# A change to a kernel

A Trainium2 kernel in raw Bass. Each change is traced through the code before it is run; then its result is given, and at the end why.

## The inputs

From the reference program:

~~~python
D_MODEL = 1024
BATCH = 1
SEQ = 256
DEPTH = 2
D_FF = 2816
GDN_HEADS = 8
GDN_DK = 128
GDN_DV = 128
CONV_K = 4
CHUNK = 64
MLA_HEADS = 8
Q_LORA = 384
KV_LORA = 256
QK_NOPE = 128
QK_ROPE = 64
V_HEAD = 128
ROPE_THETA = 10000.0
Q_BLOCK = 128
EPS = 1e-6
N_MOD = 9
GDN_QK = GDN_HEADS * GDN_DK
GDN_V = GDN_HEADS * GDN_DV
GDN_CONV_C = 2 * GDN_QK + GDN_V
MLA_QK = QK_NOPE + QK_ROPE
IN_SIZES = (GDN_CONV_C, GDN_V, GDN_HEADS, GDN_HEADS, Q_LORA, KV_LORA, QK_ROPE, D_MODEL, D_MODEL)
N_IN = GDN_CONV_C + GDN_V + 2 * GDN_HEADS + Q_LORA + KV_LORA + QK_ROPE + 2 * D_MODEL
GRID_W = 64
CTX_LEN = 256
N_MIXERS = 3
SSD_D_INNER = 2 * D_MODEL
SSD_HEAD_DIM = 64
SSD_N_HEADS = SSD_D_INNER // SSD_HEAD_DIM
SSD_N_GROUPS = 4
SSD_D_STATE = 128
SSD_CONV_W = 5
SSD_CHUNK = 128
SSD_GN = SSD_N_GROUPS * SSD_D_STATE
SSD_CONV_DIM = SSD_D_INNER + 2 * SSD_GN
SSD_IN_DIM = SSD_D_INNER + SSD_CONV_DIM + 2 * SSD_N_HEADS
POOL_WINDOWS = (2, 4, 8, 16)
POOL_GROUPS = 4
HY_ORDER = 2
def setup_inputs(seed=0):
    out = dict(first_inputs(seed))
    for name, value in second_inputs(seed + 1).items():
        if name != "x":
            out[name + "_2"] = value
    return out
def setup_inputs(seed=0):
    import zlib
    import numpy as np
    out = dict(_drawn_inputs(seed))
    spreads = {}
    factors = {'ada_b': 2.724,
     'mla_q_lat_gain': 8.0,
     'mla_kv_lat_gain': 4.514,
     'mla_q_norm': 8.0,
     'mla_k_norm': 8.0,
     'ctx_2': 3.927,
     'c_ctx_2': 3.368,
     'ssd_conv_b_2': 8.0,
     'ssd_d_2': 6.351,
     'ssd_norm_g_2': 13.66,
     'pool_b_2': 33.154,
     'pool_scale_2': 7.406}
    for name, (base, spread) in spreads.items():
        noise = np.random.default_rng([zlib.crc32(name.encode()), seed]).standard_normal(out[name].shape)
        drawn = base * np.exp(spread * noise) if base else spread * noise
        out[name] = __import__('jax').numpy.asarray(drawn.astype(out[name].dtype))
    for name, factor in factors.items():
        out[name] = (out[name] * factor).astype(out[name].dtype)
    return out
~~~

## The kernel

This version passes the check below. Parts that the changes do not touch are left out, as marked.

~~~python
import math
from contextlib import ExitStack
import numpy as np
import concourse.bass as bass
from concourse import mybir
from concourse.alu_op_type import AluOpType as ALU
ACT = mybir.ActivationFunctionType
F32, F32R, I32 = mybir.dt.float32, mybir.dt.float32r, mybir.dt.int32
AX = mybir.AxisListType
P = 128
T = 256
D = 1024
KD = D // P
FT = 2816 // P
EPS = 1e-6
N_MOD = 9
DEPTH = 2
UNIT = 8
SLOTS = 8
# ... lines 20 to 26 stand in the diff
LEVELS = 5
HALF = P // 2
PAIRS = GROUP // 2
MERGES = PAIRS * (LEVELS + 1)
GROWN = PAIRS * (LEVELS + 2)
NEG = -1.0e30
SH = 32
ROWS = 2 * SH
N_X, N_BC = 16, 4
SW_RING = 6
Z_BANKS = (4, 7)
TINY = 1.0e-30
Q_TILES, K_TILES = 8, 8
LAT_Q, LAT_KV = 3, 2
ROPE = 64
ATTN_AHEAD = 3
SCALE = 192.0 ** -0.5
CONST = {}
_at = 0
for _name, _n in (
    ("ident", P), ("ones", P), ("eps", 1), ("neg", 3 * P), ("first_t", HALF), ("eye", HALF), ("masks", LEVELS * HALF), ("rot", P),
    ("attn", 3 * P), ("inv_freq", 1), ("row", 31), ("row_0", 31), ("row_1", 31), ("half_0", 1), ("half_1", 1), ("q_scale", 1), ("lat_scale", 1), ("pick2", ROWS),
):
    CONST[_name] = (_at, _n)
    _at += _n
N_CONST = _at
N_FIRST = sum(CONST["eps"])
PAR1 = {}
_at = 0
for _name, _n in (
    ("ada_b", N_MOD * KD), ("gain", 3 * KD), ("conv", 24 * 4), ("out_gain", 1), ("lat_gain", 5),
    ("q_norm", 2), ("k_norm", 2), ("a_log", 1), ("dt_bias", 1),
):
    PAR1[_name] = (_at, _n)
    _at += _n
N_PAR1 = _at
PAR2 = {}
_at = 0
for _name, _n in (
    ("ada_b", N_MOD * KD), ("gain", 3 * KD), ("conv", 24 * 5), ("conv_b", 24), ("d_skip", 16), ("norm_g", 16),
    ("a_log", 1), ("dt_bias", 1), ("pool_b", KD), ("pool_scale", KD), ("final_g", KD),
):
    PAR2[_name] = (_at, _n)
    _at += _n
N_PAR2 = _at
WINDOWS = (2, 4, 8, 16)
GRID_W = 64
def constants():
# ... lines 75 to 134 left out
    for at, v in parts:
        c[at : at + v.shape[0], 0] = v
    return c
def first_mix_units(w_in, q_up, kv_up, branch_a, branch_b, w_out):
    at = np.cumsum([0, 3072, 1024, 8, 8, 384, 256, 64, 1024, 1024])
    part = [w_in[:, a:b] for a, b in zip(at[:-1], at[1:])]
    qkv, z, b_raw, a_raw, q_lat, kv_lat, k_pe, gate_a, gate_b = part
    pad = lambda n: np.zeros((D, n), np.float32)
    ba = np.concatenate([b_raw, pad(24), a_raw, pad(88)], 1)
    proj = np.concatenate([qkv, ba, q_lat, kv_lat, k_pe, k_pe, z], 1)
    out = [by_tile(proj)]
    q = q_up.reshape(384, HEADS, 192)
    q = np.concatenate([q[:, :, :P].reshape(384, -1), q[:, :, P:].reshape(384, -1)], 1)
    q = tiles(np.concatenate([q, np.zeros((P, q.shape[1]), np.float32)], 0))
    out.append(q.transpose(1, 0, 2, 3).reshape(6, 8, P, P).transpose(0, 2, 1, 3))
    kv = kv_up.reshape(256, HEADS, 256)
    k = tiles(kv[:, :, :P].reshape(256, -1)).transpose(1, 0, 2, 3).reshape(2, 8, P, P)
    out.append(k.transpose(0, 2, 1, 3))
    out.append(by_row(kv[:, :, P:].reshape(256, -1)))
    gate_b, branch_a, branch_b = by_tile(gate_b), by_tile(branch_a), by_tile(branch_b)
    kinds = dict(a=branch_a, b=branch_b, g=gate_b)
    gates = np.stack([kinds[kind][m] for kind, m in GATE_UNITS])
    out += [by_tile(gate_a), gates, by_tile(w_out)]
    return out
EARLY_A = 4
GATE_UNITS = [("a", _m) for _m in range(EARLY_A)] + [("g", 0), ("g", 1)]
for _m in range(KD):
    GATE_UNITS += [("a", _m)] * (_m >= EARLY_A) + [("b", _m)] + ([("g", _m + 2)] if _m + 2 < KD else [])
def y_steps(kind, m):
    done = [unit for unit in GATE_UNITS if unit[0] != "g"]
    return done.index((kind, m)) + 1
def ssd_in_units(w_in, context):
    xbc = w_in[:, 2048:5120][:, : (20 if context else 24) * P]
    dt = np.concatenate([w_in[:, 5120:5184], np.zeros((D, P - 64), np.float32)], 1)
    xs, bc = xbc[:, : N_X * P], xbc[:, N_X * P :]
    return [by_tile(np.concatenate([bc, dt, xs], 1))]
def ssd_out_units(w_in, w_out):
    out = tiles(w_out).reshape(4, 4, 4, 2, P, P).transpose(0, 2, 3, 1, 4, 5).reshape(KD * 2, UNIT, P, P)
    return [by_tile(w_in[:, :2048]), out.transpose(0, 2, 1, 3)]
def pool_units(w):
    w = w.reshape(4, 2, P, 2, P).transpose(0, 3, 1, 2, 4)
    return [w.reshape(2, UNIT, P, P).transpose(0, 2, 1, 3)]
def ada_tiles(w):
    return w.T.reshape(-1, P, D)
class Stage:
    def __init__(self, kind, block, layer, n=0, on_ctx=False, n_conv=0, vec=0, n_vec=3, ada0=0, ada_n=0,
                 gate_add=0.0, gate_scale=None, what=None, ada_units=ADA_UNITS, late_gate=False):
        self.kind, self.block, self.layer = kind, block, layer
        self.n = n
        self.on_ctx = on_ctx
        self.n_conv = n_conv
        self.vec, self.ada0, self.ada_n = vec, ada0, ada_n
        self.n_vec = n_vec
        self.gate_add, self.gate_scale = gate_add, gate_scale
        self.what = what
        self.ada_units = ada_units
# ... lines 191 to 197 stand in the diff
        if self.block == 1:
            at, n = PAR1[name]
            return p.par1[:, self.layer, at : at + n]
        at, n = PAR2[name]
        return p.par2[:, self.layer, at : at + n]
    def at(self, name):
        return self.base.get(name, 0)
UNITS = {"ffn": 2 * FT + FT, "project": 39, "up": 10, "attn": KD, "gates": 32, "mix": N_X, "ssd_out": N_X, "pool": 2}
def units_of(st):
# ... lines 207 to 212 stand in the diff
    if kind == "prep":
        n = dict(mod_prep=st.n_vec)
# ... lines 215 to 221 stand in the diff
        n = dict(proj_out=39, conv_step=2 * 24, conv_done=24, act_done=24, sq_done=16, sums_done=1,
                 inv_step=2, inv_ready=2, o_root=2, len_row=16, normed=16, conv_pad=4,
                 gdn_step=4, rows_ready=3, cols_ready=1, gate_fn=6, cols_done=1)
    if kind == "gdn":
        n = dict(gdn_step=2 * PAIRS, cols_ready=1, exp_cum=1, rows_done=8,
                 kb_ready=8, exponent_ready=16, row_exp=8, decay_ready=8, pairs_done=8, pairs_used=16, sq_done=8,
                 inv_grown=2 * GROWN, turned_done=8, turned_used=8, first_turned=2 * PAIRS, conv_pad=1,
                 first_both=4 * PAIRS, lp_done=2 * MERGES, lq_done=2 * MERGES, new_ready=2 * MERGES, wu_done=8,
                 v0_ready=8, state_done=8, state_ready=8, v1_done=8, v1_ready=8, o_done=8,
                 out_ready=8, sums_done=1, inv_step=2, o_inv=1, o_sq=8, o_root=2, len_row=8, o_gated=8, oa_ready=8)
    if kind == "up":
        n = dict(lat_sq=6, up_out=20, up_summed=20, up_sq=20, lat_sum=1, lat_ready=5, lat_var=2,
                 lat_root=1, lat_rows=2, lat_scaled=5, lat_rounded=5, rope_in=5, rope_out=5, rope_step=10, rope_turned=5,
                 rinv_rows=2, values_out=4, head_var=4, cols_done=1, cols_ready=2)
    if kind == "attn":
        n = dict(head_rinv=8, head_normed=8, masked=8, scored=8, weighed=8, weights_out=8, weights_turned=8, ob_out=8,
                 mixed=8, max_ready=8, exped=8, den_ready=8, gate_act=KD, o_rounded=4, o_split=4)
    if kind == "gates":
        n = dict(gate_act=KD, y_step=16, o_split=1, o_rounded=1, y_split=3, y_rounded=3, y_ready=8, x_ready=8)
    if kind == "ssd_in":
        k = st.n_conv
        n = dict(sturned=10 if st.on_ctx else 8, sturn_out=10 if st.on_ctx else 8, cols_done=1, cols_ready=1)
        n |= dict(xw_ready=16, state_sum=8, state_out=8) if st.on_ctx else dict(tables_rounded=1, cb_done=4, cb_out=4)
        n |= dict(proj_out=k + 1, conv_step=3 * k, conv_done=k, act_done=k, conv_pad=4,
                 gate_fn=5 if st.on_ctx else 6, dt_step=6 if st.on_ctx else 7, dt_ready=1 if st.on_ctx else 2)
    if kind == "mix":
        n = dict(tables_rounded=1, g_row=64, sx_exp=64, g_exp=64,
                 c_dec=64, sw_ready=64, sy_part=32, sy_out=16, gate_act=16, sz_made=16, sz_gated=16, sz_sq=16, sz_added=12)
    if kind == "ssd_out":
        n = dict(sz_summed=3, sz_var=4, o_root=2, len_row=4, gy_scaled=16, mix_rounded=16, mix_split=16, x_ready=8)
    if kind == "pool":
# ... lines 253 to 259 stand in the diff
            n |= dict(c_row_full=16, c_row_ready=1)
    if st.late_gate:
        n |= dict(mod_prep=2)
    return n
def plan_of(stages):
    base, unit, tile = {}, 0, 0
    for st in stages:
        st.base = dict(base)
        st.unit0 = unit
        tile += st.ada_n
        unit += units_of(st)
        for name, k in signals(st).items():
            base[name] = base.get(name, 0) + k
    return unit, tile, base
class Program:
    def __init__(self, nc, ctx, stages, dram):
        self.nc, self.stages, self.dram = nc, stages, dram
        self.n_units, self.n_ada, self.total = plan_of(stages)
        self.ctx = ctx
        sb = lambda name, shape, dt=F32: ctx.enter_context(nc.sbuf_tensor(name, shape, dt))
        self.w_lo = self.over("w_lo", 0, [P, SLOTS, UNIT, P], F32R)
        self.raw = sb("raw", [P, SLOTS, UNIT * P])
        self.w_hi = sb("w_hi", [P, SLOTS, UNIT, P], F32R)
        self.ada_w = sb("ada_w", [P, ADA_SLOTS, D])
        self.ada_raw = sb("ada_raw", [P, self.n_ada])
        self.x = sb("x", [P, KD, T])
        self.h_hi = sb("h_hi", [P, KD, T], F32R)
        self.h_lo = sb("h_lo", [P, KD, T], F32R)
        self.tmp = sb("tmp", [P, KD, T])
        self.sq_sum = self.tmp[:, 4]
        self.sq_part = self.tmp[:, 5:7]
        self.c_row = self.tmp[:, 0:4].rearrange("p m n -> p (m n)")
        self.rinv = sb("rinv", [P, T])
        self.var = sb("var", [P, T])
        self.mean = sb("mean", [P, 2])
        self.root = sb("root", [P, 2])
        self.table = sb("table", [P, 1])
        self.const = sb("const", [P, N_CONST])
        self.ident_r = self.over("ident_r", 0, [P, P], F32R)
        self.par1 = sb("par1", [P, DEPTH, N_PAR1])
        self.par2 = sb("par2", [P, DEPTH, N_PAR2])
        self.pick_r = sb("pick_r", [P, ROWS], F32R)
        self.len_parts = self.over("len_parts", 0, [P, T], F32R)
        self.scols = sb("scols", [P, 2, 2, 64])
        self.mod = sb("mod", [P, N_MOD, KD])
        self.mod_a = sb("mod_a", [P, 3, KD])
        self.mod_g = sb("mod_g", [P, 3, KD])
        self.row_parts = self.over("row_parts", 0, [P, T], F32R)
# ... lines 308 to 322 left out
        self.qkv = self.over("qkv", 0, [P, 24, T])
# ... lines 324 to 366 left out
        self.c_exp = self.tmp[:, 0:4]
        self.sz_sums = self.tmp[:, 4:8]
# ... lines 369 to 381 left out
        self.positions = self.tmp[:, 4].bitcast(I32)
        self.angle = self.tmp[:, 5]
        self.inv_h = self.tmp[:, 0:GROUP].rearrange("p i (b c n) -> p i b c n", b=2, c=2)
        self.inv_t = self.tmp[:, GROUP : 2 * GROUP]
# ... lines 386 to 390 left out
        self.psum = ctx.enter_context(nc.psum_tensor("psum", [P, 8, 512], F32))
        self.sem = {}
# ... lines 393 to 407 left out
        at, n = CONST[name]
        return self.const[:, at : at + n]
    def pick(self, name, t):
        at = CONST[name][0]
# ... lines 412 to 422 left out
def groups(eng, n, per, body):
    whole = n // per
    for c in range(per):
        body(0, c)
    if whole > 1:
        with eng.Fori(1, whole) as g:
            for c in range(per):
                body(g, c)
    for c in range(n - whole * per):
        body(whole, c)
# ... lines 433 to 453 left out
def load_units(p, sp, late):
# ... lines 455 to 463 left out
    for to, src in late:
# ... lines 465 to 476 left out
def first_pair(p, pe, st, outs):
# ... lines 478 to 480 left out
    for b, out in enumerate(halves):
        pe.wait_ge(p.sem["lo_ready"], u0 + b + 1)
        for k in range(UNIT):
            if b == 0:
                pe.wait_ge(p.sem["h_rounded"], a("h_rounded") - KD + k + 1)
# ... lines 486 to 489 left out
    for b, out in enumerate(halves):
        for k in range(UNIT):
            if b == 0:
                pe.wait_ge(p.sem["h_ready"], a("h_ready") - KD + k + 1)
# ... lines 494 to 520 left out
            split_hi(p, act, HEAD_SPLITS.index(s))
def head_vector(p, dve, st, first):
    dve.wait_ge(p.sem["head_row_ready"], 1)
    for s in range(st.ada_n):
        ada_dot(p, dve, s, p.head_row[:])
        if s == 5:
            dve.wait_ge(p.sem["loaded"], p.n_loads)
            last_square(p, dve, first)
        if s == 12:
            root_vector(p, dve, first)
        if s in HEAD_SPLITS:
            split_lo(p, dve, HEAD_SPLITS.index(s))
def ada_by(st, unit):
    return st.ada0 + min(unit, st.ada_units) * st.ada_n // st.ada_units
def prep_vector(p, dve, st):
    v, n, prep = p.nc.vector, st.n, st.at("mod_prep")
    k = st.n_vec * KD
    dve.wait_ge(p.sem["ada_summed"], st.ada0 + 3 * n * KD + k)
    raw = p.ada_raw[:, st.ada0 + 3 * n * KD : st.ada0 + 3 * n * KD + k]
    mod = p.mod[:, 3 * n : 3 * n + st.n_vec]
    v.tensor_tensor(
        mod.rearrange("p v m -> p (v m)"), raw, st.par(p, "ada_b")[:, 3 * n * KD : 3 * n * KD + k], ALU.add
    ).then_inc(p.sem["mod_prep"], 1)
    dve.wait_ge(p.sem["mod_prep"], prep + 1)
    v.scalar_tensor_tensor(
        p.mod_a[:, n], mod[:, 1], 1.0, st.par(p, "gain")[:, n * KD : n * KD + KD], ALU.add, ALU.mult
    ).then_inc(p.sem["mod_prep"], 1)
    if st.n_vec == 3:
        v.tensor_scalar(p.mod_g[:, n], mod[:, 2], st.gate_add, st.gate_scale[n], ALU.add, ALU.mult).then_inc(
            p.sem["mod_prep"], 1)
    dve.wait_ge(p.sem["mod_prep"], prep + st.n_vec)
def late_gate(p, dve, st):
    v, n, done = p.nc.vector, st.n, st.at("mod_prep")
    at = (3 * n + 2) * KD
    dve.wait_ge(p.sem["ada_summed"], at + KD)
    v.tensor_tensor(
        p.mod[:, 3 * n + 2], p.ada_raw[:, at : at + KD], st.par(p, "ada_b")[:, at : at + KD], ALU.add
    ).then_inc(p.sem["mod_prep"], 1)
    dve.wait_ge(p.sem["mod_prep"], done + 1)
    v.tensor_scalar(p.mod_g[:, n], p.mod[:, 3 * n + 2], st.gate_add, st.gate_scale[n], ALU.add, ALU.mult).then_inc(
        p.sem["mod_prep"], 1)
    dve.wait_ge(p.sem["mod_prep"], done + 2)
def norm_gpsimd(p, pool, st):
    a, x, mult = st.at, st.x(p), ALU.mult
    if st.unit0 and not st.gathered:
        pool.wait_ge(p.sem["ada_summed"], a("ada_summed"))
    if a("h_ready"):
        pool.wait_ge(p.sem["h_ready"], a("h_ready"))
# ... lines 569 to 575 stand in the diff
        p.nc.gpsimd.tensor_tensor(to, x[:, m], x[:, m], mult).then_inc(p.sem["sq_ready"], 1)
        step += 1
        if st.gathered and m:
            pool.wait_ge(p.sem["sq_ready"], step)
            p.nc.gpsimd.tensor_tensor(p.sq_sum, p.sq_sum, to, ALU.add).then_inc(p.sem["sq_ready"], 1)
            step += 1
def last_square(p, dve, st):
    a, x, m = st.at, st.x(p), KD - 1
    if st.on_ctx:
        dve.wait_ge(p.sem["fetched"], 16)
    if st.unit0:
        dve.wait_ge(p.sem["ada_summed"], a("ada_summed"))
    if a("h_ready"):
        dve.wait_ge(p.sem["h_ready"], a("h_ready"))
    if a("x_ready"):
        dve.wait_ge(p.sem["x_ready"], a("x_ready"))
    p.nc.vector.tensor_tensor(p.tmp[:, m], x[:, m], x[:, m], ALU.mult).then_inc(p.sem["last_sq"], 1)
def norm_tensor(p, pe, st):
    a, mm, ones = st.at, p.nc.tensor.matmul, p.c("ones")[:, 0:1]
# ... lines 595 to 604 stand in the diff
            ins = mm(p.psum[:, 2, c : c + 1], sq[:, c * P : c * P + P], ones, start=m == 0 and c == 0,
                     stop=m == len(squares), skip_group_check=True)
    ins.then_inc(p.sem["sum_done"], 1)
    pe.wait_ge(p.sem["norm_step"], a("norm_step") + 1)
    for c in range(2):
        ins = mm(p.psum[:, 3, c * P : c * P + P], p.root[:, c : c + 1].to_broadcast([P, P]), p.c("ident"),
# ... lines 611 to 622 stand in the diff
    if st.unit0:
        split_hi(p, act, st.unit0 + AHEAD)
        root_scalar(p, act, st)
    if st.whole:
        return
    for m in range(KD):
        act.wait_ge(p.sem["scaled"], a("scaled") + m + 1)
        p.nc.scalar.activation(
            p.h_hi[:, m], p.tmp[:, m], ACT.Identity, bias=p.mod[:, 3 * st.n, m : m + 1]
        ).then_inc(p.sem["h_rounded"], 1)
    for s in range(AHEAD + 1 if st.unit0 else len(HEAD_SPLITS), AHEAD + 2):
        split_hi(p, act, st.unit0 + s)
def lead(p, dve, st):
    nxt = st.norm
    if nxt.kind == "norm":
        prep_vector(p, dve, nxt.prep)
        split_lo(p, dve, nxt.unit0 + AHEAD)
    nxt.led = True
def norm_vector(p, dve, st):
    nc, a, x = p.nc, st.at, st.x(p)
    if not st.unit0:
        prep_vector(p, dve, st.prep)
    else:
        last_square(p, dve, st)
        if st.prepped:
            split_lo(p, dve, st.behind.unit0 + AHEAD + 1)
        if not st.led:
            split_lo(p, dve, st.unit0 + AHEAD)
        if not st.led and not st.prepped:
            prep_vector(p, dve, st.prep)
        root_vector(p, dve, st)
    dve.wait_ge(p.sem["rinv_ready"], a("rinv_ready") + 1)
    for m in range(KD):
        nc.vector.scalar_tensor_tensor(
            p.tmp[:, m], x[:, m], p.mod_a[:, st.n, m : m + 1], p.psum[:, 3, 0:T], ALU.mult, ALU.mult
        ).then_inc(p.sem["scaled"], 1)
    if st.whole:
        return
    for m in range(KD):
        norm_lo(p, dve, st, m)
    for s in range(AHEAD + 1 if st.unit0 else len(HEAD_SPLITS), AHEAD + 2):
        split_lo(p, dve, st.unit0 + s)
def norm_lo(p, dve, st, m):
    dve.wait_ge(p.sem["h_rounded"], st.at("h_rounded") + m + 1)
    p.nc.vector.scalar_tensor_tensor(
        p.h_lo[:, m], p.tmp[:, m], p.mod[:, 3 * st.n, m : m + 1], p.h_hi[:, m].bitcast(F32), ALU.add, ALU.subtract
    ).then_inc(p.sem["h_ready"], 1)
def ffn_tensor(p, pe, st):
# ... lines 671 to 689 left out
    for m in range(KD):
        if m >= 4:
            pe.wait_ge(p.sem["x_ready"], a("x_ready") + m - 3)
# ... lines 693 to 703 left out
def ffn_scalar(p, act, st):
    a, u0, nc = st.at, st.unit0, p.nc
    if st.ada_n:
        act.wait_ge(p.sem["h_ready"], a("h_ready"))
# ... lines 708 to 727 left out
def ffn_vector(p, dve, st):
# ... lines 729 to 754 left out
    for j in range(FT):
# ... lines 756 to 758 left out
        for m, end in enumerate(ends):
            if j == min(end + 1, FT - 1):
# ... lines 761 to 766 left out
                ).then_inc(p.sem["x_ready"], 1)
# ... lines 768 to 770 left out
def project_tensor(p, pe, st):
# ... lines 772 to 783 left out
    for t in range(8, 39):
# ... lines 785 to 790 left out
        for h in lengths_at(t):
# ... lines 792 to 794 left out
        if t == FIRST_ROWS:
            pe.wait_ge(p.sem["normed"], a("normed") + 16)
# ... lines 797 to 803 left out
LENGTH_BANKS = (2, 3, 6)
def lengths_at(t):
    h = 3 * (t - FIRST_LENGTH)
    return range(max(h, 0), max(min(h + 3, 16), 0))
# ... lines 808 to 817 left out
def length_row(p, pe, st, t):
    if t == 0:
        pe.wait_ge(p.sem["inv_ready"], st.at("inv_ready") + 2)
    if t >= 3:
        pe.wait_ge(p.sem["normed"], st.at("normed") + t - 2)
    p.nc.tensor.matmul(
        p.psum[:, LENGTH_BANKS[t % 3], 0:T], p.pick_r[:, t : t + 1].to_broadcast([P, P]), p.len_parts[:],
        start=True, stop=True).then_inc(p.sem["len_row"], 1)
def project_scalar(p, act, st):
    a, u0, nc = st.at, st.unit0, p.nc
    w = st.par(p, "conv").rearrange("p (t j) -> p t j", j=4)
    if st.layer == 0:
        act.wait_ge(p.sem["h_ready"], a("h_ready"))
# ... lines 831 to 834 left out
    def head(g, c):
# ... lines 836 to 842 left out
        nc.scalar.activation(p.qkv[:, t], raw, ACT.Copy, scale=w[:, t, 3:4])
# ... lines 844 to 847 left out
    def silu(g, c):
# ... lines 849 to 851 left out
        nc.scalar.activation(p.qkv[:, t], p.qkv[:, t], ACT.Silu).then_inc(p.sem["act_done"], 1)
# ... lines 853 to 875 left out
    soft, fn = p.soft[32 : 32 + HEADS], a("gate_fn")
    act.wait_ge(p.sem["proj_out"], a("proj_out") + 25)
    f(p.rows[0:HEADS], ba[0:HEADS], ACT.Tanh, scale=0.5).then_inc(p.sem["gate_fn"], 1)
    f(p.exp_a[32 : 32 + HEADS], st.par(p, "a_log")[32 : 32 + HEADS], ACT.Exp).then_inc(p.sem["gate_fn"], 1)
    f(soft, ba[32 : 32 + HEADS], ACT.Abs, bias=dt_bias).then_inc(p.sem["gate_fn"], 1)
    act.wait_ge(p.sem["gate_fn"], fn + 3)
    f(soft, soft, ACT.Exp, scale=-1.0).then_inc(p.sem["gate_fn"], 1)
    act.wait_ge(p.sem["gate_fn"], fn + 4)
    f(soft, soft, ACT.Ln, bias=1.0).then_inc(p.sem["gate_fn"], 1)
def project_gpsimd(p, pool, st):
    a, nc = st.at, p.nc
    def one(g, c):
        t = g * 4 + c
        pool.wait_ge(p.sem["act_done"], t + (a("act_done") + 1))
        nc.gpsimd.tensor_tensor(p.inv[:, t], p.qkv[:, t], p.qkv[:, t], ALU.mult).then_inc(p.sem["sq_done"], 1)
    if st.unit0:
        pool.wait_ge(p.sem["unit_done"], st.unit0)
    for s in range(4):
        nc.gpsimd.memset(p.conv_in[:, s, 0:3], 0.0).then_inc(p.sem["conv_pad"], 1)
    if st.layer == 0:
        pool.wait_ge(p.sem["unit_done"], st.unit0 + 1)
        trig_gpsimd(p, pool)
    groups(pool, 16, 4, one)
def project_vector(p, dve, st):
    a, u0, nc = st.at, st.unit0, p.nc
    w = st.par(p, "conv").rearrange("p (t j) -> p t j", j=4)
    dve.wait_ge(p.sem["conv_pad"], a("conv_pad") + 4)
    def conv(g, c):
        t = g * 8 + c
        if c > 1 or not isinstance(g, int) or g:
            split_lo(p, dve, u0 + AHEAD + c, g)
        dve.wait_ge(p.sem["proj_out"], g * 8 + (a("proj_out") + c + 1))
        out, src = p.qkv[:, t], p.conv_in[:, c % 4]
        for j in range(3):
            if j:
                dve.wait_ge(p.sem["conv_step"], g * 16 + (a("conv_step") + 2 * c + j))
            nc.vector.scalar_tensor_tensor(
                out, src[:, j : j + T], w[:, t, j : j + 1], out, ALU.mult, ALU.add
            ).then_inc(p.sem["conv_step" if j < 2 else "conv_done"], 1)
    for t in range(24):
        conv(t // 8, t % 8)
        if t == 21:
            rows, step = p.rinv[0:16], a("inv_step")
            dve.wait_ge(p.sem["sums_done"], a("sums_done") + 1)
            nc.vector.tensor_scalar(rows, p.psum[0:16, 7, 0:T], 1.0, EPS, ALU.mult, ALU.add).then_inc(
                p.sem["inv_step"], 1)
            dve.wait_ge(p.sem["inv_step"], step + 1)
            nc.vector.reciprocal(rows, rows).then_inc(p.sem["inv_step"], 1)
# ... lines 924 to 929 stand in the diff
            nc.vector.tensor_tensor(
                p.len_parts[ROWS : ROWS + 16], p.rinv[0:16], p.len_parts[0:16].bitcast(F32), ALU.subtract
            ).then_inc(p.sem["inv_ready"], 1)
        if t == 29:
            gate_vector(p, dve, st)
        if t == 34:
            dve.wait_ge(p.sem["gate_fn"], a("gate_fn") + 6)
# ... lines 937 to 948 stand in the diff
                p.sem["cols_ready"], 1)
        if t > FIRST_ROWS:
            if t == FIRST_ROWS + 1:
                dve.wait_ge(p.sem["cols_ready"], a("cols_ready") + 1)
            decays(p, dve, st.gdn, 2 * (t - FIRST_ROWS - 1), 2 * (t - FIRST_ROWS))
def gate_vector(p, dve, st):
    a, v, step = st.at, p.nc.vector, st.at("gdn_step")
    def link(ins):
        nonlocal step
        step += 1
        ins.then_inc(p.sem["gdn_step"], 1)
        dve.wait_ge(p.sem["gdn_step"], step)
    beta, raw_g, cum = p.rows[0:HEADS], p.rows2[32 : 32 + HEADS], p.rows[32 : 32 + HEADS]
    dve.wait_ge(p.sem["gate_fn"], a("gate_fn") + 1)
    link(v.tensor_scalar(beta, beta, 0.5, 0.5, ALU.mult, ALU.add))
    dve.wait_ge(p.sem["gate_fn"], a("gate_fn") + 5)
    link(v.tensor_scalar(raw_g, p.lat[32 : 32 + HEADS, 6], st.par(p, "dt_bias")[32 : 32 + HEADS], 0.0, ALU.add, ALU.max))
    link(v.tensor_tensor(raw_g, raw_g, p.soft[32 : 32 + HEADS], ALU.add))
    link(v.tensor_scalar(raw_g, raw_g, p.exp_a[32 : 32 + HEADS], -1.0, ALU.mult, ALU.mult))
    for c in range(2):
        part = slice(c * P, c * P + P)
        v.tensor_tensor_scan(
            cum[:, part], p.c("ones")[32 : 32 + HEADS], raw_g[:, part], 0.0, ALU.mult, ALU.add
        ).then_inc(p.sem["rows_ready"], 1)
ROW_BANKS = ((2, 3, 6, 7), (0, 1, 2, 3))
PAIR_BANKS = ((0, 1, 4, 5), (4, 5, 6, 7))
def decays(p, dve, gdn, first, last):
    a, v = gdn.at, p.nc.vector
    for h in range(first, last):
        i, bank = h % GROUP, ROW_BANKS[h // GROUP][h % GROUP]
        dve.wait_ge(p.sem["rows_done"], a("rows_done") + h + 1)
        v.tensor_tensor(p.kb[:, i], p.qkv[:, 8 + h], p.psum[:, bank, T : 2 * T], ALU.mult).then_inc(
            p.sem["kb_ready"], 1)
        for c in range(2):
            v.scalar_tensor_tensor(
                p.decay[:, i, c * P : c * P + P], p.psum[:, bank, c * P : c * P + P],
                p.cols[:, c, 1, h : h + 1], p.c("neg")[:, 0:P], ALU.subtract, ALU.add,
            ).then_inc(p.sem["exponent_ready"], 1)
def gdn_vector(p, dve, st):
    a, v = st.at, p.nc.vector
    step = a("gdn_step")
    masks = p.c("masks").rearrange("p (l n) -> p l n", n=HALF)
    def scores(gq):
        nonlocal step
        for i in range(GROUP):
            h = gq * GROUP + i
            if gq:
# ... lines 996 to 1018 left out
    def levels(gq):
        at = lambda name, per: a(name) + gq * per
        with dve.Fori(0, LEVELS) as level:
# ... lines 1022 to 1029 left out
            for b in range(PAIRS):
                dve.wait_ge(p.sem["lq_done"], level * PAIRS + (at("lq_done", MERGES) + b + 1))
                grown = p.tmp[:, 2 * b : 2 * b + 2].rearrange("p i n -> p (i n)")
# ... lines 1033 to 1064 left out
def o_gate(p, dve, gdn, h):
    dve.wait_ge(p.sem["o_sq"], gdn.at("o_sq") + h + 1)
    p.nc.vector.tensor_tensor(p.qkv[:, h], p.qkv[:, h], p.z[:, h], ALU.mult).then_inc(p.sem["o_gated"], 1)
# ... lines 1068 to 1073 left out
def o_scale(p, dve, gdn, h):
    dve.wait_ge(p.sem["o_gated"], gdn.at("o_gated") + h + 1)
    dve.wait_ge(p.sem["len_row"], gdn.at("len_row") + h + 1)
    p.nc.vector.scalar_tensor_tensor(
        p.qkv[:, h], p.qkv[:, h], gdn.par(p, "out_gain"), p.psum[:, 4 + h % 2, 0:T], ALU.mult, ALU.mult
# ... lines 1079 to 1096 left out
def gdn_gpsimd(p, pool, st):
# ... lines 1098 to 1101 left out
    for h in range(HEADS):
        pool.wait_ge(p.sem["row_exp"], a("row_exp") + h + 1)
        pool.wait_ge(p.sem["pairs_done"], a("pairs_done") + h + 1)
        v.tensor_tensor(p.qkv[:, h, P:T], p.qkv[:, h, P:T], p.exp_row[:, h % GROUP], ALU.mult).then_inc(p.sem["sq_done"], 1)
# ... lines 1106 to 1109 left out
def gdn_scalar(p, act, st):
# ... lines 1111 to 1150 left out
    def outs(gq):
        for i in range(GROUP):
            h = gq * GROUP + i
            act.wait_ge(p.sem["o_done"], a("o_done") + h + 1)
            f(p.qkv[:, h], p.psum[:, 4 + i, 0:T], ACT.Copy).then_inc(p.sem["out_ready"], 1)
    def squares(gq):
        for i in range(GROUP):
            h = gq * GROUP + i
            act.wait_ge(p.sem["out_ready"], a("out_ready") + h + 1)
            f(p.o_square(h), p.qkv[:, h], ACT.Square).then_inc(p.sem["o_sq"], 1)
# ... lines 1161 to 1184 left out
    squares(0)
    latents(0, LAT_Q)
    outs(1)
    squares(1)
# ... lines 1189 to 1197 left out
def gdn_tensor(p, pe, st):
# ... lines 1199 to 1201 left out
    def pair_tiles(gq):
        for i in range(GROUP):
# ... lines 1204 to 1207 left out
            for c in range(2):
                part = slice(c * P, c * P + P)
                k = p.qkv[:, 8 + h, part]
                mm(p.psum[:, bank, part], k, p.kb[:, i, part], start=True, stop=True)
                ins = mm(p.psum[:, bank, T + c * P : T + c * P + P], k, p.qkv[:, h, part], start=True, stop=True)
            ins.then_inc(p.sem["pairs_done"], 1)
            pe.wait_ge(p.sem["row_exp"], a("row_exp") + h + 1)
            for n, src in enumerate((8 + h, 8 + h, 16 + h, 16 + h)):
                part = slice(n % 2 * P, n % 2 * P + P)
                ins = nc.tensor.transpose(p.psum[:, ROW_BANKS[gq][i], n * P : n * P + P], p.qkv[:, src, part], ident)
            ins.then_inc(p.sem["turned_done"], 1)
    def inverse(gq):
        at = lambda name, per: a(name) + gq * per
# ... lines 1221 to 1290 left out
    def outs(gq):
        for i in range(GROUP):
# ... lines 1293 to 1296 left out
            mm(p.psum[:, 4 + i, P:T], p.w_s[:, i, P:T], p.qkv[:, h, P:T], start=True, stop=False)
# ... lines 1298 to 1323 left out
def o_length(p, pe, gdn, h):
# ... lines 1325 to 1330 left out
    ).then_inc(p.sem["len_row"], 1)
TWO_PI = (6.28125, 0.0019350051879882812, 3.0199159819567e-07)
ROUND = 12582912.0
def trig_gpsimd(p, pool):
    v, step, shifted = p.nc.gpsimd, 0, p.tmp[:, 6]
# ... lines 1336 to 1360 left out
def up_gpsimd(p, pool, st):
    a, nc = st.at, p.nc
    for j in range(N_UP):
# ... lines 1364 to 1367 left out
        nc.gpsimd.tensor_tensor(p.tmp[:, j % 8], src, src, ALU.mult).then_inc(p.sem["up_sq"], 1)
def up_tensor(p, pe, st):
# ... lines 1370 to 1383 left out
    def total(j):
        pe.wait_ge(p.sem["up_sq"], a("up_sq") + j + 1)
        sq = p.tmp[:, j % 8]
        if j < 8:
            ins = mm(rows, p.pick("row", j), sq, start=j == 0, stop=False, skip_group_check=True)
        elif j < 12:
# ... lines 1390 to 1450 left out
def up_scalar(p, act, st):
    a, u0, nc, f = st.at, st.unit0, p.nc, p.nc.scalar.activation
    for j in range(N_UP):
# ... lines 1454 to 1461 left out
        elif j % 4 == 0:
# ... lines 1463 to 1533 left out
def gate_a_scalar(p, act, attn, m):
    act.wait_ge(p.sem["unit_done"], attn.unit0 + m + 1)
    p.nc.scalar.activation(p.tmp[:, m], p.psum[:, GATE_A_BANKS[m], 0:T], ACT.Tanh, scale=0.5).then_inc(p.sem["gate_act"], 1)
# ... lines 1537 to 1545 left out
def early_y(p, dve, gates, m):
    dve.wait_ge(p.sem["unit_done"], gates.unit0 + m + 1)
    p.nc.vector.scalar_tensor_tensor(
        p.y[:, m], p.tmp[:, m], 1.0, p.psum[:, OUT_BANKS[m], 0:T], ALU.add, ALU.mult
# ... lines 1550 to 1552 left out
    q0, q1, both = slice(0, P), slice(P, T), slice(0, T)
# ... lines 1554 to 1605 left out
def attn_vector(p, dve, st):
# ... lines 1607 to 1618 left out
    for i in range(HEADS + 1):
# ... lines 1620 to 1644 left out
        if i < 4:
            pair = slice(2 * i, 2 * i + 2)
            dve.wait_ge(p.sem["o_rounded"], a("o_rounded") + i + 1)
            v.tensor_tensor(p.oa_lo[:, pair], p.qkv[:, pair], p.oa_hi[:, pair].bitcast(F32), ALU.subtract).then_inc(
# ... lines 1649 to 1653 left out
def attn_scalar(p, act, st):
# ... lines 1655 to 1658 left out
    for i in range(HEADS + ATTN_AHEAD + 1):
# ... lines 1660 to 1670 left out
        if i < 4:
# ... lines 1672 to 1674 left out
            f(p.oa_hi[:, pair], p.qkv[:, pair], ACT.Copy).then_inc(p.sem["o_rounded"], 1)
# ... lines 1676 to 1689 left out
def gates_tensor(p, pe, st):
    a, u0 = st.at, st.unit0
    freed = []
    for n, (kind, m) in enumerate(GATE_UNITS):
# ... lines 1694 to 1696 left out
        sem, count = freed[n - 4]
# ... lines 1698 to 1701 left out
        hi, lo = dict(g=(p.h_hi, p.h_lo), a=(p.oa_hi, p.oa_lo), b=(p.ob_hi, p.ob_lo))[kind]
# ... lines 1703 to 1706 left out
    for m in range(KD):
        s = u0 + len(GATE_UNITS) + m
        pe.wait_ge(p.sem["lo_ready"], s + 1)
        if m >= 4:
            pe.wait_ge(p.sem["x_ready"], a("x_ready") + m - 3)
# ... lines 1712 to 1726 left out
    for n, (kind, m) in enumerate(GATE_UNITS):
# ... lines 1728 to 1741 left out
def gates_vector(p, dve, st):
# ... lines 1743 to 1751 left out
    for n, (kind, m) in enumerate(GATE_UNITS):
        if n >= 3:
            split_lo(p, dve, u0 + AHEAD + n)
        if kind == "a" and n >= EARLY_A:
            dve.wait_ge(p.sem["unit_done"], u0 + n + 1)
            v.scalar_tensor_tensor(
                p.y[:, m], p.tmp[:, m], 1.0, p.psum[:, OUT_BANKS[n % 4], 0:T], ALU.add, ALU.mult
# ... lines 1759 to 1772 left out
    for m in range(KD):
# ... lines 1774 to 1779 left out
        ).then_inc(p.sem["x_ready"], 1)
SSD_BANKS = (5, 4, 7, 6)
def turned_at(st, u):
    if st.on_ctx and u in (8, 9):
# ... lines 1784 to 1792 left out
def ssd_in_tensor(p, pe, st):
    a, u0, mm, ident, n_bc = st.at, st.unit0, p.nc.tensor.matmul, p.c("ident"), st.n_dt
    last = 7 + 2 * st.on_ctx
    def turn(j):
        s0, s1 = turned_pair(st, j)
        pe.wait_ge(p.sem["act_done"], a("act_done") + (s1 - N_X + 1 if s1 >= N_X else s1 + n_bc + 1))
# ... lines 1799 to 1810 left out
    def b_by_c(g):
        pe.wait_ge(p.sem["act_done"], a("act_done") + N_BC + g + 1)
# ... lines 1813 to 1843 left out
        if not st.on_ctx and u in (17, 19, 21, 23):
            b_by_c((u - 17) // 2)
        if st.on_ctx and u in (16, 20):
# ... lines 1847 to 1859 left out
def ssd_in_scalar(p, act, st):
# ... lines 1861 to 1864 left out
    def silu(k):
# ... lines 1866 to 1868 left out
        f(tile, tile, ACT.Silu).then_inc(p.sem["act_done"], 1)
# ... lines 1870 to 1909 left out
        if not st.on_ctx and u in (18, 20, 22, 24):
# ... lines 1911 to 2069 left out
        bank = 5 + q // 2 % 2
# ... lines 2071 to 2156 left out
def mix_vector(p, dve, st):
# ... lines 2158 to 2173 left out
    for q in range(SH):
# ... lines 2175 to 2181 left out
        elif q >= 4:
# ... lines 2183 to 2194 left out
def ssd_out_tensor(p, pe, st):
    a, u0, mm = st.at, st.unit0, p.nc.tensor.matmul
    def row(g):
# ... lines 2198 to 2200 left out
        mm(p.psum[:, g, 0:T], p.c("ident")[0:16, g : g + 1].to_broadcast([16, P]), rows[0:16],
           start=True, stop=True).then_inc(p.sem["len_row"], 1)
# ... lines 2203 to 2241 left out
def ssd_out_vector(p, dve, st):
# ... lines 2243 to 2247 left out
    for g in range(4):
        dve.wait_ge(p.sem["len_row"], a("len_row") + g + 1)
# ... lines 2250 to 2271 left out
def out_x(p, dve, st, x, m):
# ... lines 2273 to 2278 left out
    ).then_inc(p.sem["x_ready"], 1)
def pool_tensor(p, pe, st):
    a, u0, mm = st.at, st.unit0, p.nc.tensor.matmul
    def turn(i):
        pe.wait_ge(p.sem["h_ready"], a("h_ready") - KD + (2 * i + 2 if i < 3 else KD))
# ... lines 2284 to 2296 left out
    def mixed(g):
# ... lines 2298 to 2303 left out
        for b in range(2):
            t = 2 * g + b
            if t >= 4:
                pe.wait_ge(p.sem["x_ready"], a("x_ready") + t - 3)
# ... lines 2308 to 2327 left out
def pool_scalar(p, act, st):
    a, f, norm = st.at, p.nc.scalar.activation, st.before
    def whole(m):
        act.wait_ge(p.sem["scaled"], norm.at("scaled") + m + 1)
        f(p.h_f32[:, m], p.tmp[:, m], ACT.Identity, bias=p.mod[:, 3 * norm.n, m : m + 1]).then_inc(p.sem["h_ready"], 1)
# ... lines 2333 to 2342 left out
    def scaled(g):
        for t in (2 * g, 2 * g + 1):
# ... lines 2345 to 2348 left out
            if t >= 2:
                act.wait_ge(p.sem["x_ready"], a("x_ready") + t - 1)
            f(p.sz[:, t % 2], p.psum[:, t % 4, 0:T], ACT.Identity,
              scale=p.mod_g[:, 1, t : t + 1], bias=p.mod_a[:, 1, t : t + 1]).then_inc(p.sem["pool_step"], 1)
    for m in range(4):
        whole(m)
    tokens(0)
    for m in range(4, 6):
        whole(m)
    tokens(1)
    for m in range(6, 8):
        whole(m)
# ... lines 2361 to 2365 left out
    scaled(0)
    high(2)
    scaled(1)
    high(3)
    split_hi(p, act, norm.unit0 + AHEAD + 1)
    scaled(2)
    scaled(3)
def pool_vector(p, dve, st):
# ... lines 2374 to 2380 left out
    def out(g):
        for t in (2 * g, 2 * g + 1):
            dve.wait_ge(p.sem["pool_step"], a("pool_step") + t + 1)
            v.tensor_tensor(x[:, t], x[:, t], p.sz[:, t % 2], ALU.add).then_inc(p.sem["x_ready"], 1)
    v.tensor_tensor(p.mod_g[:, 1], p.mod_g[:, 1], st.par(p, "pool_scale"), ALU.mult).then_inc(p.sem["pool_factor"], 1)
    prep_vector(p, dve, st.norm.prep)
    st.norm.prepped = True
# ... lines 2388 to 2397 left out
def final_vector(p, dve, st):
    last_square(p, dve, st)
    root_vector(p, dve, st)
    dve.wait_ge(p.sem["rinv_ready"], st.at("rinv_ready") + 1)
    for m in range(KD):
        p.nc.vector.scalar_tensor_tensor(
            p.tmp[:, m], p.x[:, m], st.par(p, "final_g")[:, m : m + 1], p.psum[:, 3, 0:T], ALU.mult, ALU.mult
        ).then_inc(p.sem["y_normed"], 1)
def fetch_scalar(p, act, st):
    if st.at("x_ready"):
        act.wait_ge(p.sem["x_ready"], st.at("x_ready"))
# ... lines 2409 to 2412 left out
STAGES = {
    "tensor": dict(norm=norm_tensor, ffn=ffn_tensor, project=project_tensor, gdn=gdn_tensor,
                   up=up_tensor, attn=attn_tensor, gates=gates_tensor, ssd_in=ssd_in_tensor,
                   mix=mix_tensor, ssd_out=ssd_out_tensor, pool=pool_tensor, final=norm_tensor),
    "scalar": dict(norm=norm_scalar, ffn=ffn_scalar, project=project_scalar, gdn=gdn_scalar, up=up_scalar,
                   attn=attn_scalar, gates=gates_scalar, ssd_in=ssd_in_scalar, mix=mix_scalar,
                   ssd_out=ssd_out_scalar, pool=pool_scalar, final=root_scalar, fetch=fetch_scalar),
    "vector": dict(norm=norm_vector, ffn=ffn_vector, project=project_vector, gdn=gdn_vector,
                   up=up_vector, attn=attn_vector, gates=gates_vector, ssd_in=ssd_in_vector,
                   mix=mix_vector, ssd_out=ssd_out_vector, pool=pool_vector, final=final_vector),
    "gpsimd": dict(norm=norm_gpsimd, final=norm_gpsimd,
# ... lines 2424 to 2426 left out
ADA_HEAD = 16
def plan():
    stages = []
    tile = 0
    def add(kind, **more):
        stages.append(Stage(kind, **more))
    def branch(n, vec, tiles, which, n_vec=3, fetch=None, **more):
        nonlocal tile
        late = not which and not n
        add("prep", n=n, n_vec=2 if late else n_vec, ada0=ADA_FIRST[which], **more)
        add("norm", n=n, **more)
        stages[-1].prep = stages[-2]
        if fetch:
            add("fetch", what=fetch, **more)
        if n != 1:
            add("ffn", n=n, vec=vec, ada0=tile, ada_n=tiles, late_gate=late, ada_units=64 if late else ADA_UNITS, **more)
            tile += tiles
    more = dict(block=1, layer=0, gate_add=1.0, gate_scale=(0.5, 0.5, 0.5))
    add("head", ada_n=ADA_HEAD, **more)
    tile += ADA_HEAD
    for layer in range(DEPTH):
        more["layer"] = layer
        branch(0, 0, (72 - ADA_HEAD, 28)[layer], layer, **more)
        branch(1, 0, 0, layer, **more)
        for kind in ("project", "gdn", "up", "attn", "gates"):
            add(kind, n=1, **more)
        branch(2, (0, 2)[layer], (44, 40)[layer], layer, fetch="ctx" if layer == DEPTH - 1 else None, **more)
    more = dict(block=2, layer=0, gate_add=0.0, gate_scale=(0.5, 1.0, 0.5))
    branch(0, 1, 40, 2, on_ctx=True, **more)
    branch(1, 1, 0, 2, n_vec=2, on_ctx=True, **more)
    add("ssd_in", n=1, n_conv=20, on_ctx=True, **more)
    branch(0, 1, 40, 3, **more)
    branch(1, 1, 0, 3, **more)
    add("ssd_in", n=1, n_conv=24, **more)
    add("mix", n=1, **more)
    add("ssd_out", n=1, **more)
    branch(2, 1, 40, 3, fetch="means", **more)
    more["layer"] = 1
    branch(0, 1, 24, 4, **more)
    branch(1, 1, 0, 4, **more)
    add("pool", n=1, **more)
    branch(2, 1, 0, 4, **more)
    add("final", **more)
    for at, st in enumerate(stages):
        if st.kind == "pool":
            st.before = next(prev for prev in reversed(stages[:at]) if prev.kind == "norm")
            st.before.whole = True
# ... lines 2474 to 2479 stand in the diff
            stages[at - 1].gdn = stages[at + 1].gdn = st
        if st.kind == "up":
            st.attn = stages[at + 1]
            st.attn.gates = stages[at + 2]
        if st.kind == "ssd_in":
            st.n_dt = N_BC if st.on_ctx else 2 * N_BC
            if st.on_ctx:
                st.next_norm = stages[at + 2]
                st.next_norm.gathered = st.next_norm.squared = True
            else:
                st.mix = stages[at + 1]
                st.mix.out = stages[at + 2]
    return stages
def build(nc, dram, out, stages):
    with ExitStack() as ctx:
        p = Program(nc, ctx, stages, dram)
        loads = [(p.par1[:], dram["par1"]), (p.x[:], dram["x"])]
        late = [(p.const[:, N_FIRST:], dram["const"][:, N_FIRST:]), (p.par2[:], dram["par2"])]
        n_loads = p.n_loads = 16 * len(loads)
        block = ctx.enter_context(nc.Block())
        first = next(st for st in stages if st.kind == "norm")
        def walk(eng, which):
            for st in stages:
                if st.kind == "project":
                    eng.wait_ge(p.sem["tables_loaded"], 48)
                if st.kind in STAGES[which] and not (which == "gpsimd" and st.squared):
                    STAGES[which][st.kind](p, eng, st)
        @block.sync
        def _(sp):
            sp.dma_start(p.head_row[:], dram["c"][0]).then_inc(p.sem["head_row_full"], 16)
            sp.dma_start(p.const[:, :N_FIRST], dram["const"][:, :N_FIRST]).then_inc(p.sem["tables_loaded"], 16)
            for to, src in loads:
                sp.dma_start(to, src).then_inc(p.sem["loaded"], 16)
            load_units(p, sp, late)
            for m in range(0, KD, 2):
                sp.wait_ge(p.sem["y_normed"], m + 2)
                sp.dma_start(out[:, m : m + 2], p.tmp[:, m : m + 2]).then_inc(p.sem["stored"], 16)
            sp.wait_ge(p.sem["stored"], 16 * KD // 2)
        @block.gpsimd
        def _(pool):
            nc.gpsimd.memset(p.rows[:], 0.0).then_inc(p.sem["rows_cleared"], 1)
            pool.wait_ge(p.sem["loaded"], n_loads)
            walk(pool, "gpsimd")
        @block.scalar
        def _(act):
            for s in range(ADA_SLOTS):
                ada_load(p, act, s)
# ... lines 2527 to 2540 left out
def gather_inputs(i):
# ... lines 2542 to 2575 left out
    return dict(stream=stream, ada=ada, par1=par1, par2=par2, c=c, x=tokens(f("x")[0]), ctx=tokens(g("ctx")[0]), means=window_means(), const=constants(),
# ... lines 2577 to 2591 left out
~~~

## The check

Each version is built for the chip and then run in the instruction-level simulator with its race detector on. The run must end, and the outputs must be finite and agree with the reference within bounds. A version can fail by a data race, a semaphore race, a deadlock, NaN or inf, wrong values, a read of memory that it has not written, or a refusal by the build. The simulator fills memory that was never written with NaN and refuses most reads of bytes that still belong to an earlier tile.

## Change 1, to the kernel above

~~~diff
--- before.py
+++ after.py
@@ -20,7 +20,7 @@
 AHEAD = 4
 ADA_SLOTS = 4
 ADA_UNITS = 60
-SQ_STEPS = 2 * (KD - 1) - 1
+LATE_SQUARES = 3
 HEAD_SPLITS = (9, 11, 13)
 HEADS = 8
 GROUP = 4
@@ -191,7 +191,7 @@
         self.late_gate = late_gate
         self.norm = None
         self.led = False
-        self.gathered = self.squared = self.whole = self.prepped = False
+        self.gathered = self.squared = self.whole = self.prepped = self.late = False
     def x(self, p):
         return p.ctx_x if self.on_ctx else p.x
     def par(self, p, name):
@@ -207,6 +207,11 @@
     if st.kind == "ssd_in":
         return st.n_conv + 1
     return UNITS.get(st.kind, 0)
+def late_squares(st):
+    return LATE_SQUARES if st.late else 0
+def sq_steps(st):
+    n = KD - 1 - late_squares(st)
+    return 2 * n - 1 if st.gathered else n
 def signals(st):
     kind = st.kind
     n = {}
@@ -215,7 +220,7 @@
     if kind == "head":
         n = dict(head_row_full=16, head_row_ready=1)
     if kind == "norm":
-        n = dict(sq_ready=SQ_STEPS if st.gathered else KD - 1, last_sq=1, sum_done=1, norm_step=1, root_ready=1, rinv_ready=1, scaled=KD, h_rounded=0 if st.whole else KD, h_ready=KD)
+        n = dict(sq_ready=sq_steps(st), last_sq=1, sum_done=1, norm_step=1, root_ready=1 + late_squares(st), rinv_ready=1, scaled=KD, h_rounded=0 if st.whole else KD, h_ready=KD)
     if kind == "ffn":
         n = dict(gate_act=FT, mid_step=2 * FT, mid_ready=FT, x_ready=KD)
     if kind == "project":
@@ -253,7 +258,7 @@
         n = dict(sturned=4, sturn_out=4, pooled=8, mix_rounded=8, mix_split=8, pool_out=6,
                  pool_factor=2, pool_step=8, x_ready=8)
     if kind == "final":
-        n = dict(sq_ready=SQ_STEPS if st.gathered else KD - 1, last_sq=1, sum_done=1, norm_step=1, root_ready=1, rinv_ready=1, y_normed=8)
+        n = dict(sq_ready=sq_steps(st), last_sq=1, sum_done=1, norm_step=1, root_ready=1, rinv_ready=1, y_normed=8)
     if st.ada_n:
         n |= dict(ada_summed=st.ada_n)
         if kind != "head":
@@ -569,7 +574,7 @@
     if st.on_ctx:
         pool.wait_ge(p.sem["fetched"], 16)
     step = a("sq_ready")
-    for m in range(KD - 1):
+    for m in range(KD - 1 - late_squares(st)):
         if a("x_ready"):
             pool.wait_ge(p.sem["x_ready"], a("x_ready") - KD + m + 1)
         to = (p.sq_sum if m == 0 else p.sq_part[:, m % 2]) if st.gathered else p.tmp[:, m]
@@ -595,10 +600,13 @@
     squares = [p.tmp[:, m] for m in range(KD - 1)]
     if st.gathered:
         squares = [p.sq_sum]
-        pe.wait_ge(p.sem["sq_ready"], a("sq_ready") + SQ_STEPS)
+        pe.wait_ge(p.sem["sq_ready"], a("sq_ready") + sq_steps(st))
+        squares += [p.tmp[:, n] for n in range(late_squares(st))]
     for m, sq in enumerate(squares + [p.tmp[:, KD - 1]]):
         if m == len(squares):
             pe.wait_ge(p.sem["last_sq"], a("last_sq") + 1)
+        elif st.late and m:
+            pe.wait_ge(p.sem["root_ready"], a("root_ready") + m)
         elif not st.gathered:
             pe.wait_ge(p.sem["sq_ready"], a("sq_ready") + m + 1)
         for c in range(2):
@@ -611,12 +619,17 @@
                  start=True, stop=True)
     ins.then_inc(p.sem["rinv_ready"], 1)
 def root_scalar(p, act, st):
+    a, x = st.at, st.x(p)
+    for n in range(late_squares(st)):
+        m = KD - 1 - late_squares(st) + n
+        act.wait_ge(p.sem["x_ready"], a("x_ready") - KD + m + 1)
+        p.nc.scalar.activation(p.tmp[:, n], x[:, m], ACT.Square).then_inc(p.sem["root_ready"], 1)
     p.nc.scalar.activation(p.table[:], p.c("eps"), ACT.Sqrt)
     act.wait_ge(p.sem["sum_done"], st.at("sum_done") + 1)
     p.nc.scalar.activation(p.mean[:], p.psum[:, 2, 0:2], ACT.Sqrt, bias=p.c("eps"), scale=1.0 / D).then_inc(
         p.sem["root_ready"], 1)
 def root_vector(p, dve, st):
-    dve.wait_ge(p.sem["root_ready"], st.at("root_ready") + 1)
+    dve.wait_ge(p.sem["root_ready"], st.at("root_ready") + late_squares(st) + 1)
     p.nc.vector.reciprocal(p.root[:], p.mean[:]).then_inc(p.sem["norm_step"], 1)
 def norm_scalar(p, act, st):
     a = st.at
@@ -924,6 +937,12 @@
             dve.wait_ge(p.sem["inv_step"], step + 2)
             nc.vector.tensor_scalar(rows, rows, p.c("q_scale")[0:16], None, ALU.mult).then_inc(p.sem["inv_ready"], 1)
     for t in range(24, 39):
+        for h in lengths_at(t - 1):
+            dve.wait_ge(p.sem["act_done"], a("act_done") + h + 1)
+            dve.wait_ge(p.sem["len_row"], a("len_row") + h + 1)
+            nc.vector.tensor_tensor(
+                p.qkv[:, h], p.qkv[:, h], p.psum[:, LENGTH_BANKS[h % 3], 0:T], ALU.mult
+            ).then_inc(p.sem["normed"], 1)
         split_lo(p, dve, u0 + AHEAD + t)
         if t == 25:
             dve.wait_ge(p.sem["o_root"], a("o_root") + 2)
@@ -937,12 +956,6 @@
             nc.vector.tensor_tensor(
                 p.gdn_parts[ROWS : 2 * ROWS], p.rows[0:ROWS], p.gdn_parts[0:ROWS].bitcast(F32), ALU.subtract
             ).then_inc(p.sem["rows_ready"], 1)
-        for h in lengths_at(t - 1):
-            dve.wait_ge(p.sem["act_done"], a("act_done") + h + 1)
-            dve.wait_ge(p.sem["len_row"], a("len_row") + h + 1)
-            nc.vector.tensor_tensor(
-                p.qkv[:, h], p.qkv[:, h], p.psum[:, LENGTH_BANKS[h % 3], 0:T], ALU.mult
-            ).then_inc(p.sem["normed"], 1)
         if t == GATE_COLS + 2:
             dve.wait_ge(p.sem["cols_done"], a("cols_done") + 1)
             nc.vector.tensor_copy(p.cols[:].rearrange("p c b h -> p (c b h)"), p.psum[:, 7, 0 : 4 * HEADS]).then_inc(
@@ -2474,6 +2487,7 @@
         if st.kind in ("ffn", "gates", "ssd_out", "pool"):
             st.norm = next(nxt for nxt in stages[at + 1 :] if nxt.kind != "prep")
             st.norm.gathered = True
+            st.norm.late = st.kind in ("ssd_out", "pool")
             if st.kind == "pool":
                 st.norm.behind = st.before
         if st.kind == "gdn":
~~~

### Trace

1. The diff, in order.
 - `SQ_STEPS` (13) goes and `LATE_SQUARES = 3` comes. `Stage` gains `late`.
 - `late_squares(st)` gives 3 or 0. `sq_steps(st)` gives 2n-1 for gathered stages and n otherwise.
 - `signals` changes for norm and final: `sq_ready=sq_steps(st)`, and for norm `root_ready=1 + late_squares(st)`.
 - `norm_gpsimd` loops over fewer m.
 - `norm_tensor` waits on `sq_steps(st)` and adds `tmp[:, 0..2]` to the squares, each behind a `root_ready` wait. Its target is still PSUM bank 2.
 - `root_scalar` writes `tmp[:, n]` from `x[:, m]` after an `x_ready` wait. `root_vector` waits for 3 more.
 - `project_vector`: the `normed` block moves ahead of `split_lo` and the t == 25 block.
 - `plan` sets `late` for the norm after `ssd_out` and after `pool`.

2. Counts. Late norm: n = 7-3 = 4, so `sq_steps` = 7. The GpSimd loop makes m = 0: 1 increment, m = 1, 2, 3: 2 each, total 7. Gathered but not late: n = 7, giving 13, the old constant. Not gathered: 7. `final` follows an ffn, so `late` is False and its fixed `root_ready=1` matches.

3. `root_ready` in a late norm, base R. ACT increments R+1, R+2, R+3 from the three Squares and R+4 from the Sqrt. On PE the list is `[sq_sum, tmp0, tmp1, tmp2]` plus `tmp7`. m = 0 takes neither branch, because `st.late and m` is false and `not st.gathered` is false; its wait is the `sq_ready` one above. m = 1, 2, 3 wait for R+1, R+2, R+3, and m = 4 waits for `last_sq`. DVE waits for R+4. All increments come from one strict-FIFO engine, so no different set of increments meets a wait. `start` is only on m = 0, c = 0 and `stop` on m = 4, so the sum covers squares 0..3 (gathered), 4, 5, 6 (late) and 7.

4. Indices on ACT: n = 0, 1, 2 gives m = 4, 5, 6, with waits X-3, X-2, X-1, where X is `a("x_ready")`. DVE increments after writing tile m, so x[:, m] is ready. Could this wait close a cycle? `norm_scalar` issues `split_hi(p, act, st.unit0 + AHEAD)` first, which is what `lead`'s `split_lo` needs, so DVE is not blocked behind `root_scalar`. No cycle appears there.

5. Is `tmp[:, 0..2]` free? After `pool`, the visible earlier users are DVE `scaled` and ACT `whole(m)`; the latter reads end in `h_ready`, which feeds PE, then pool output, then `x_ready`. The next writer of tmp0..2 is DVE in `norm_vector`, behind `rinv_ready`, issued by PE after its sums. `c_row` also occupies tmp[0:4], but a late norm does not follow an ffn. Other users inside pool and ssd_out are in left-out lines; nothing is concluded from them. Square from SBUF to SBUF with fp32 operands is legal on ACT, and `x` is already written.

6. PSUM bank 2. What did the removed count protect besides squares? The norm writes `mm(p.psum[:, 2, c : c + 1], ..., start=m == 0 and c == 0`. In the pool stage ACT reads `p.psum[:, t % 4, 0:T]` in `scaled`: t = 0..7 reads banks 0, 1, 2, 3, 0, 1, 2, 3. Tile t = 6 is therefore read from bank 2, columns 0:256, which include the norm's columns 0 and 1.

7. The old order, with B the pool stage's base for `x_ready` (X = B+8). PE needed all 13 `sq_ready` steps. The last square, m = 6, waits for X-8+7 = B+7, i.e. DVE's `out` of t = 6, which waits for `pool_step` 7, which ACT increments after its read of bank 2 for t = 6. So ACT's last bank-2 read preceded the first norm matmul.

8. The new order. PE needs only 7 steps. The last GpSimd square is m = 3, waiting for B+4, i.e. `out` of t = 3. Follow PE: its output for t = 6 waits for `x_ready` B+3 and t = 7 for B+4, both already met by then, along with the mix operands from `high(3)`, which ACT issues before `scaled(2)`. Then `norm_tensor` begins and its first wait is the 7-step `sq_ready`.
 Follow ACT: t = 4 needs B+3, t = 5 needs B+4, and t = 6 needs B+5 before it reads bank 2. B+5 is DVE's `out` of t = 4. Nothing PE waited for implies B+5, let alone completion of the t = 6 read.

9. Do the new waits restore it? `root_ready` R+1 means only x tile 4 was squared. In fact ACT's Squares come after `scaled(3)` in ACT's program, so m = 1 onward is ordered behind the bank-2 read. But m = 0, both c = 0 and c = 1 on `sq_sum`, is issued before any `root_ready` wait. Those two matmuls write columns 0 and 1 of bank 2 with no edge to the ACT read of t = 6. The tail of `pool_tensor` is left out; no printed wait there orders the read.
 PE's own order only places them after PE's write of t = 6. They would also overwrite two columns of that unread output. The Trainium skill's PSUM page says a TensorE write and a ScalarE access of one bank and quadrant at once is a collision, so even disjoint columns would need ordering; here the columns coincide.

10. The same question for `ssd_out`: its output banks are in left-out lines, so nothing is claimed. Bank 3, used for the broadcast, is written only after `norm_step`, which follows `root_ready` R+4 and so ACT's reads in pool.

11. `project_vector` move. The block keeps its waits on `act_done` and `len_row`. The latter needs PE's `length_row`, whose t = 0 case waits for `inv_ready` +2, part of which comes from the t == 25 block. If the first length fell at unit 24, the moved block at t = 25 would wait ahead of its own producer. The value of `FIRST_LENGTH` is left out, so this is not established. Units needed by PE at t-1 were split four iterations earlier, so moving ahead of `split_lo` starves nothing there.

12. Weighing. The counts, the sum and the new buffer close. The unclosed point is the earlier release of PE: the `sq_sum` matmuls into PSUM bank 2 after the pool stage are unordered with ACT's read of output tile 6 in that bank. The chain of waits lacks this edge on every schedule, and a race detector should report it before values are compared. The unseen `FIRST_LENGTH` leaves a smaller chance of a deadlock. The forecast is a data race.

Verdict before the run: it fails with a data race (chance of passing: 12 in 100).

### Result

The version failed with a data race.

~~~text
PsumBankConflict: PSUM bank conflict (core 0): Activation READ(psum) and the earlier PE WRITE(psum) both use PSUM bank 2, partitions 0-31, and nothing orders them: the earlier instruction is PE instruction #21106 and engine Activation is only synchronized with PE instructions through #21098.
Prior Instruction I-32227 :  PE Matmult out=[dt.float32@psum_set+1025:[[4096, 128], [1, 1]]] in=[dt.float32@const_set+128:[[1763, 128], [1, 1]], dt.float32@tmp_set+1152:[[2048, 128], [1, 128]]] start_tensor_calc=False stop_tensor_calc=False tile_size=(128, 128) tile_position=(0, 0) 
Current Instruction I-6332 : ACT Activation wait:S[x_ready]>=93 out=[dt.float32@sz_set:[[512, 128], [1, 256]]] in=[dt.float32@psum_set+1024:[[4096, 128], [1, 256]], dt.float32@mod_a_set+14:[[24, 128], [1, 1]], dt.float32@mod_g_set+14:[[24, 128], [1, 1]], 0] func=ActivationFunctionType.Identity  update:S[pool_step]++1
~~~

## Trying a fix

Step 8 found it: psum_set+1024 with mod_a_set+14 is ACT's tile 6 read, x_ready>=93 its B+5 with B = 88; psum_set+1025 with tmp_set+1152 is PE's sq_sum matmul, c = 1. A late norm needs x_ready X-1 again, which serves ssd_out too.

~~~diff
--- before.py
+++ after.py
@@ -602,4 +602,6 @@
         squares = [p.sq_sum]
         pe.wait_ge(p.sem["sq_ready"], a("sq_ready") + sq_steps(st))
+        if st.late:
+            pe.wait_ge(p.sem["x_ready"], a("x_ready") - 1)
         squares += [p.tmp[:, n] for n in range(late_squares(st))]
     for m, sq in enumerate(squares + [p.tmp[:, KD - 1]]):
~~~

In pool, X-1 = 95 is DVE's `out` of tile 6, after `pool_step` 7 and so after the ACT read. The wait adds no increment and needs only PE output already issued, so no cycle appears. Both project stages precede pool, and the run passed them, which makes the `FIRST_LENGTH` deadlock unlikely. The remaining risk is a later conflict, such as a left-out user of `tmp[:, 0:3]` in pool. Chance of passing: 88 in 100.

The patched version passed the check.

The run confirms that nothing else fails the check, the moved `normed` block included; the patched version was not run on a chip. The patch cures the fault and keeps the late squares. It gives up the two `sq_sum` matmuls' overlap with the residual adds of tiles 4 to 6. In pool, a wait for its seventh `pool_step` would be a narrower edge. No run shows that the norm after `ssd_out` needs the wait.

## Why change 1 failed

The Trainium skill's PSUM page lets no two engines access one bank and quadrant at the same time. The first matmul into a reused bank and quadrant must therefore be ordered after the last read of it, and a later matmul's wait comes too late. Before the change that order came indirectly: the full `sq_ready` count included the square of tile 6, which waited for DVE to have added that tile's output.

The fault can also show on a chip, depending on timing. Columns 0 and 1 of tile 6 can be overwritten unread, and an overlap in time is a collision.

The trace in hindsight. The forecast of a data race was right. Steps 6 to 9 decided it: the shared bank, the shorter count, and the first two matmuls issued before any `root_ready` wait.

Steps 5 and 10 stopped at left-out lines for pool and `ssd_out`, and step 9 noted the unseen tail of `pool_tensor`; the message's lack of synchronization settles that tail. Step 11 left `FIRST_LENGTH` open. The patched version keeps the moved `normed` block and passed, so there is no deadlock there. It also keeps the late squares on ScalarE. Its added wait applies to the norm after `ssd_out` as well, but the bank reads that it would order there stand in left-out lines.

To carry over. When some producers behind a counted wait move to another engine, check which earlier accesses of reused memory the old count implied. Then check that the first write into that memory, here a PSUM bank, and not just the later ones, is still ordered after them.
